# A change to a kernel

A Trainium2 kernel in raw Bass. Each change is traced through the code before it is run; then its result is given, and at the end why.

## The inputs

From the reference program:

~~~python
D_MODEL = 1024
BATCH = 1
SEQ = 1024
DEPTH = 2
SSM_HEADS = 16
SSM_HEAD_DIM = 64
SSM_INNER = SSM_HEADS * SSM_HEAD_DIM
SSM_GROUPS = 2
SSM_STATE = 128
SSM_CONV = 5
SSM_CHUNK = 128
SSM_XBC = SSM_INNER + 2 * SSM_GROUPS * SSM_STATE
POOL_WIDTH = D_MODEL
POOL_WINDOWS = (2, 4, 8, 16)
POOL_GROUP = POOL_WIDTH // len(POOL_WINDOWS)
EVEN_IN = SSM_INNER + SSM_XBC + 2 * SSM_HEADS + POOL_WIDTH
EVEN_MIX = SSM_INNER + POOL_WIDTH
ATT_HEADS = 8
ATT_HEAD_DIM = 64
ATT_BLOCK = 128
REL_BUCKETS = 32
REL_MAX_DIST = 128
FF = 2816
FF_CONV = 3
EPS = 1e-6
N_EVEN = (DEPTH + 1) // 2
N_ODD = DEPTH // 2
kernel_name = 'hybrid_ssd_pool_diffattn_encoder'
~~~

The reference program's inputs, by name, type and shape:

~~~text
x: float32 [1, 1024, 1024]
c: float32 [1, 1024]
norm_g: float32 [2, 4, 1024]
w_ada: float32 [2, 1024, 6144]
b_ada: float32 [2, 6144]
e_w_in: float32 [1, 1024, 3616]
e_conv_w: float32 [1, 5, 1536]
e_conv_b: float32 [1, 1536]
e_dt_bias: float32 [1, 2, 16]
e_a_log: float32 [1, 2, 16]
e_d_skip: float32 [1, 16]
e_ssm_norm: float32 [1, 1024]
e_pool_w: float32 [1, 4, 256, 256]
e_pool_scale: float32 [1, 1024]
e_w_out: float32 [1, 2048, 1024]
o_w_qkv: float32 [1, 1024, 3072]
o_lam_q1: float32 [1, 64]
o_lam_k1: float32 [1, 64]
o_lam_q2: float32 [1, 64]
o_lam_k2: float32 [1, 64]
o_subln: float32 [1, 128]
o_w_o: float32 [1, 1024, 1024]
rel_table: float32 [32, 8]
f_w_up: float32 [2, 1024, 5632]
f_conv_w: float32 [2, 3, 2816]
f_conv_b: float32 [2, 2816]
f_w_down: float32 [2, 2816, 1024]
~~~

## The kernel

This version passes the check below. Parts that the changes do not touch are left out, as marked.

~~~python
from contextlib import ExitStack
import numpy as np
import concourse.bass as bass
from concourse import mybir
P = 128
SEQ = 1024
D = 1024
KT = D // P
CH = SEQ // P
HALF = 512
SSM_HEADS, SSM_HEAD_DIM, SSM_GROUPS, SSM_STATE = 16, 64, 2, 128
HPG = SSM_HEADS // SSM_GROUPS
# ... lines 13 to 28 left out
U_DT, U_U, U_XS, U_Z = 0, 1, 9, 21
U_OUTB, U_OUTA = 29, 37
U_FFN0, U_ATT, U_WO, U_FFN1 = 45, 111, 135, 143
U_END = 209
ADA_START, ADA_XS, ADA_Z, ADA_END = 8, 24, 34, 48
ADA_PE, ADA_POOL, ADA_DVE = (0, 1, 4), (2, 6), (3, 5, 7)
ADA_IN_XS = (1, 1, 1, 1, 1, 0, 1, 1, 1, 1, 1, 0)
def build(nc, io, out):
    ctx = ExitStack()
    with ctx:
        base = (nc.sbuf_base + 31) // 32 * 32
        KB = 1024
        def at(name, kb, shape, dt=F32):
            return nc.alloc_sbuf_tensor_at(name, shape, dt, offset=base + int(kb * KB))
        def sem(name):
            return ctx.enter_context(nc.semaphore(name))
        X = at("x_res", 0, [P, KT, SEQ])
        Hh = at("h_hi", 32, [P, KT, SEQ], F32R)
        Hl = at("h_lo", 64, [P, KT, SEQ], F32R)
# ... lines 48 to 51 left out
        AR = 120
# ... lines 53 to 55 left out
        O = at("mix_out", AR + 49, [P, KT, SEQ])
# ... lines 57 to 61 left out
        xbc = at("xbc_T", AR, [P, 12, SEQ])
# ... lines 63 to 75 left out
        MS = AR + 82
        ident = at("ident", MS, [P, P])
        ones = at("ones", MS + 0.5, [P, P])
        par = at("params", MS + 1, [P, 4, P])
        mods = at("mods", MS + 3, [P, 96])
# ... lines 81 to 87 left out
        ada_r = [at("ada_part0", AR + 80.25, [P, 256]), at("ada_part1", MS + 4.25, [P, 256])]
        nlam = at("neg_lam", MS + 3.9375, [P, 8])
        NR = ADA_END - ADA_START
        pick = at("pick_row", MS + 5.25, [P, 2 * NR - 1])
# ... lines 92 to 95 left out
        pG = ctx.enter_context(nc.psum_tensor("psum_gemm", [P, 2, 1024], F32))
        pM = ctx.enter_context(nc.psum_tensor("psum_misc", [P, 2, 1024], F32))
        def scratch(name, shape):
            return nc.dram_tensor(name, shape, F32, kind="Internal").ap()
        z_dram = scratch("z_scratch", [KT, P, SEQ])
        yp_dram = scratch("yp_scratch", [KT, P, SEQ])
        acc_dram = scratch("acc_scratch", [KT, P, SEQ])
        o_dram = scratch("o_scratch", [ATT_HEADS, P, SEQ])
# ... lines 104 to 110 stand in the diff
        s_atl, s_lam, s_f, s_fc, s_fs = (sem("att_tables_loaded"), sem("lambda_steps"), sem("bias_rows_done"),
                                                  sem("bias_rows_copied"), sem("bias_saved"))
# ... lines 113 to 143 left out
        def load_unit(sp, u0, i, src):
            s, nk = u0 % 2, src.shape[1]
            if u0 >= 2:
                sp.wait_ge(s_lo, u0 - 1 + 2 * i)
            sp.dma_start(w_raw[:, s, :].rearrange("p (k c) -> p k c", k=nk), src).then_inc(s_loaded[s], 16)
        def split_hi(act, u0, i=0):
            s = u0 % 2
            act.wait_ge(s_loaded[s], 16 * (u0 // 2 + 1) + 16 * i)
            if u0 >= 2:
                act.wait_ge(s_used, u0 - 1 + 2 * i)
            act.activation(w_hi[:, s], w_raw[:, s], ACT.Copy).then_inc(s_hi, 1)
        def split_lo(dve, u0, i=0):
            s = u0 % 2
            dve.wait_ge(s_hi, u0 + 1 + 2 * i)
            dve.tensor_tensor(w_lo[:, s], w_raw[:, s], w_hi[:, s].bitcast(F32), ALU.subtract).then_inc(s_lo, 1)
        def gemm_tile(pe, u0, ps, nk=KT, cw=P, m=0, rh=None, rl=None, k_wait=None, ks=None):
            s = u0 % 2
            for k in ks or range(nk):
                if k_wait:
                    k_wait(k)
                wh = w_hi[:, s, k * cw + m * P:k * cw + m * P + P]
                wl = w_lo[:, s, k * cw + m * P:k * cw + m * P + P]
                for n in range(2):
                    o, c = ps[:, n * HALF:(n + 1) * HALF], slice(n * HALF, (n + 1) * HALF)
                    pe.matmul(o, wh, rh[:, k, c], start=(k == 0), stop=False)
                    pe.matmul(o, wh, rl[:, k, c], start=False, stop=False)
                for n in range(2):
                    o, c = ps[:, n * HALF:(n + 1) * HALF], slice(n * HALF, (n + 1) * HALF)
                    last = pe.matmul(o, wl, rh[:, k, c], start=False, stop=(k == nk - 1))
            return last
        phases = {}
        def barrier(eng, who):
            phases[who] = phases.get(who, 0) + 1
            eng.drain().then_inc(s_phase, 1)
            eng.wait_ge(s_phase, 4 * phases[who])
# ... lines 179 to 201 left out
        def sums_pe(pe, tile, first=True, last=True):
            for c in range(CH):
                mm = pe.matmul(pM[:, 1, c:c + 1], tile[:, c * P:(c + 1) * P], ones[:, 0:1],
# ... lines 205 to 228 left out
        def shift_pe(pe, e, u, x):
            s = (u + x) % 2
            pe.wait_ge(s_lo, u + x + 1)
            for w in (w_hi, w_lo):
                for k in range(KT):
                    mm = pe.matmul(pG[:, 0, 2 * x:2 * x + 2], w[:, s, k * P:(k + 1) * P],
# ... lines 235 to 243 left out
        def unnormed_pe(pe, e, dst):
            n = e // 2 - 1
            pe.wait_ge(s_wf, 32 * (n + 1))
            def unit(k, x):
                for h in range(2):
                    c = slice(h * HALF, (h + 1) * HALF)
                    mm = pe.matmul(dst(x)[:, c], w_f[:, x, k * P:(k + 1) * P], Hf[:, k, c], start=(k == 0), stop=(k == KT - 1))
# ... lines 251 to 267 left out
        def residual(who, eng, e, g, a=None, u=None):
# ... lines 269 to 302 left out
        def norm(who, eng, e, src, a, b, between=None, after_first=None):
# ... lines 304 to 447 left out
        def sp_program(sp):
# ... lines 449 to 469 left out
            for n in range(2):
                sp.dma_start(xin[:, :, n * HALF:(n + 1) * HALF],
                             io["x"][0].rearrange("(c p) d -> p c d", p=P)[:, :, n * HALF:(n + 1) * HALF]
# ... lines 473 to 486 left out
            for u in range(0, U_OUTB):
                if u + 3 < U_OUTB:
                    load_unit(sp, u + 3, 0, unit_src(w_in, 0, 8, in_cols(u + 3), P))
                elif u + 3 < U_OUTB + 2:
# ... lines 491 to 496 stand in the diff
                with sp.Fori(0, n // 2) as i:
                    for s in range(2):
                        load_unit(sp, u0 + s, i, src(2 * i + s))
            pairs(U_OUTB + 2, 6, lambda j: unit_src(w_out, 8, 8, (j + 2) * P, P))
# ... lines 501 to 503 left out
            for v in range(3 * ATT_HEADS):
                if v == 2:
                    load_first(sp, 4, U_ATT, [unit_src(wq, 0, 8, c * P, P) for c in (8, 0)])
                if v == 4:
                    sp.wait_ge(s_resV, res_v(4, KT - 1))
                    sp.dma_start(x_dram.rearrange("k p s -> p k s"), X[:]).then_inc(s_xsp, 16)
                h, j = v // 3, v % 3
# ... lines 511 to 517 stand in the diff
            ffn_stream(sp, 1, U_FFN1)
        def ffn_stream(sp, layer, u0):
# ... lines 520 to 532 left out
            with sp.Fori(0, 4) as i:
                for j in range(12):
                    u = u0 + 18 + j
                    s = u % 2
                    sp.wait_ge(s_lo, u - 1 + 12 * i)
# ... lines 538 to 543 left out
        def setup_pool(pool):
            pool.memset(ident[:], 0.0).then_inc(s_ident, 1)
# ... lines 546 to 551 left out
            pool.memset(pick[:, NR - 1:NR], 1.0).then_inc(s_ident, 1)
# ... lines 553 to 754 left out
        def inproj_dve(dve):
# ... lines 756 to 765 left out
            for j in range(8):
# ... lines 767 to 780 left out
                dve.scalar_tensor_tensor(pg[:, s], w[:, s, 8:8 + SEQ], 1.0 / POOL_WINDOWS[g],
                                         up[:, s, 8:8 + SEQ], ALU.mult, ALU.subtract).then_inc(s_pg, 1)
                for b in ada_of(u)[1 if j >= 4 else 2:]:
                    ada_dve(dve, b)
            for j in range(12):
# ... lines 786 to 788 left out
                for k in range(1, 5):
                    if k > 1:
                        dve.wait_ge(s_cch, 3 * j + k - 1)
                    dve.scalar_tensor_tensor(ca[:, s], cp[:, s, k:k + SEQ], par[:, 1, P_CW + k * 12 + j:P_CW + k * 12 + j + 1],
                                             ca[:, s], ALU.mult, ALU.add).then_inc(s_cch if k < 4 else s_conv, 1)
# ... lines 794 to 800 left out
            dve.tensor_copy(ada_r[1][0:NR, :], pM[0:NR, 1, 512:768]).then_inc(s_mods, 1)
        def inproj_pool(pool):
# ... lines 803 to 823 left out
            for j in range(8):
                u = U_Z + j
                pool.wait_ge(s_evin[u % 2], u // 2 + 1)
                pool.dma_start(z_dram[j], cp[:, j % 2, 0:SEQ]).then_inc(s_zs[j % 2], 16)
# ... lines 828 to 831 left out
        def yp_save(pool, n):
            for m in range(2):
                pool.wait_ge(s_ype, 4 * n + 2 * m + 2)
                pool.dma_start(yp_dram[2 * (3 - n) + m], (ca, tb)[n == 3][:, m, 0:SEQ]).then_inc(s_dts if n == 3 else s_yps[m], 16)
        s_ypl = [sem("o_loaded_first"), sem("o_loaded_rest")]
        LOAD_A = 3
        def load_tiles(pool, dst, dram, n=KT):
# ... lines 839 to 854 stand in the diff
                gemm_tile(pe, u0 + s, pG[:, s], rh=Hh, rl=Hl, k_wait=k_wait if i is first else None
                          ).then_inc(s_used, 1)
            first = 0
            body(first, 0)
            body(first, 1)
            with pe.Fori(1, 4) as i:
# ... lines 861 to 888 stand in the diff
                for h in range(2):
                    if (l, h) != (0, 0):
                        scale_coef(dve, l, h)
                    gate_coef(dve, l, h)
            def shift(n):
                o = SHIFTS[n][0] * 48 + SHIFTS[n][1] * 8
                return mods[:, o:o + 8]
            for n in range(len(SHIFTS)):
                dve.tensor_copy(bhl[:, n, :, 0], shift(n)).then_inc(s_small, 1)
# ... lines 898 to 912 stand in the diff
        mask = at("mask", AR + 65, [P, 2, P])
        maskR = at("mask_r", AR + 66, [P, 2, P], F32R)
# ... lines 915 to 924 left out
        offE = at("off_decay", AR + 79, [P, CH, 32])
# ... lines 926 to 928 left out
        aS = at("a_S", 72, [P, CH, 32])
        csS = at("cs_S", 73, [P, CH, 32])
# ... lines 931 to 941 stand in the diff
        s_sp, s_spe, s_cs2, s_csc = (sem("softplus_steps"), sem("softplus_exp"),
                                                  sem("cumsum_done"), sem("cumsum_copied"))
# ... lines 944 to 948 left out
        s_xw, s_Sp, s_st, s_off, s_tmp, s_yacc = ([sem("xw0"), sem("xw1")], [sem("S0"), sem("S1")],
# ... lines 950 to 952 left out
        s_yt, s_yz = sem("y_transposed"), sem("y_gated")
# ... lines 954 to 956 left out
        def ssd1_pool(pool):
# ... lines 958 to 981 left out
            pool.tensor_copy(identR[:], ident[:]).then_inc(s_sc, 1)
# ... lines 983 to 985 left out
        def ssd1_pe(pe):
# ... lines 987 to 1013 left out
            for g in range(2):
                for c in range(CH):
                    cc = slice(c * P, (c + 1) * P)
                    last = pe.matmul(pM[:, g, cc], xbc[:, 8 + g, cc], xbc[:, 10 + g, cc], start=True, stop=True)
                last.then_inc(s_bt, 1)
            pe.wait_ge(s_csc, 2)
            for c in range(CH):
                last = pe.transpose(pG[0:32, 1, c * P:(c + 1) * P], csS[:, c], ident[:])
            last.then_inc(s_cs2, 1)
# ... lines 1023 to 1028 stand in the diff
                    act.activation(sp_[:, 2], sp_[:, 1], ACT.Exp, scale=-1.0).then_inc(s_spe, 1)
                    act.activation(alog[:], alog[:], ACT.Exp).then_inc(s_spe, 1)
            act.wait_ge(s_csc, 7)
            act.activation(offE[:], arg[:, 0], ACT.Exp).then_inc(s_ex, 1)
            act.activation(w0[:], arg[:, 1], ACT.Exp).then_inc(s_ex, 1)
            act.activation(dec[:], totS[:], ACT.Exp).then_inc(s_ex, 1)
            for g in range(2):
                act.wait_ge(s_bt, g + 3)
                act.activation(Gm[:, g], pM[:, g], ACT.Copy)
            act.wait_ge(s_cs2, 2)
            act.activation(T2[0:32, :], pG[0:32, 1], ACT.Copy).then_inc(s_T2h, 1)
        def ssd1_dve(dve):
# ... lines 1041 to 1067 left out
            for h in range(2):
                dve.tensor_copy(BS[:, 4 * h:4 * h + 4].rearrange("p c n -> p (c n)"), pM[:, h]).then_inc(s_bc, 1)
# ... lines 1070 to 1078 left out
            dve.tensor_tensor(arg[:, 0, :, b], totS[:, :, b], csS[:, :, b], ALU.subtract).then_inc(s_csc, 1)
            dve.tensor_tensor(arg[:, 1, :, f], totS[:, :, f], csS[:, :, f], ALU.subtract).then_inc(s_csc, 1)
# ... lines 1081 to 1086 left out
            dve.tensor_tensor(T2[32:64, :], pG[0:32, 1], T2[0:32, :].bitcast(F32), ALU.subtract).then_inc(s_T2l, 1)
# ... lines 1088 to 1114 left out
        def diag_act(act):
            for h in range(SSM_HEADS):
                for d in range(2):
# ... lines 1118 to 1120 left out
                    for c in range(CH):
                        last = act.activation(E_[:, h % 2, d, c * P:(c + 1) * P], pG[:, d, c * P:(c + 1) * P], ACT.Exp,
                                              bias=csb[:, c, 16 * d + h:16 * d + h + 1])
                    last.then_inc(s_exp, 1)
        def by_chunk(ap):
            return ap.rearrange("p (c q) -> p c q", c=CH)
# ... lines 1127 to 1132 stand in the diff
            for h in range(SSM_HEADS):
                pool.wait_ge(s_exp, 2 * h + 1)
                e = by_chunk(E_[:, h % 2, 0])
                pool.tensor_tensor(e, e, dt_of(0, h), ALU.mult).then_inc(s_xd, 1)
        def diag_dve(dve):
            def evac(h):
                dve.wait_ge(s_y, h + 1)
                ps = pM[:, (h % 4) // 2, (h % 2) * HALF:(h % 2) * HALF + HALF].rearrange("p (c q) -> p c q", c=CH)
                dve.scalar_tensor_tensor(yS[:, :, h * 64:(h + 1) * 64], xS[:, :, h * 64:(h + 1) * 64],
                                         dskip[:, h:h + 1], ps, ALU.mult, ALU.add).then_inc(s_yev, 1)
            for h in range(SSM_HEADS):
                dve.wait_ge(s_exp, 2 * h + 2)
                e = by_chunk(E_[:, h % 2, 1])
# ... lines 1146 to 1150 left out
                dve.tensor_tensor(E_[:, h % 2, 1], E_[:, h % 2, 1], E_[:, h % 2, 0], ALU.add).then_inc(s_sum, 1)
# ... lines 1152 to 1154 left out
                dve.tensor_tensor(W_[:, h % 4], E_[:, h % 2, 1], Gm[:, h // HPG], ALU.mult).then_inc(s_M, 1)
            for h in range(SSM_HEADS - 4, SSM_HEADS):
                evac(h)
        def heads_of(t, c, d):
# ... lines 1159 to 1182 stand in the diff
                c = t if d == 0 else CH - 1 - t
                pool.wait_ge(s_tmp[d], t)
                if n[0]:
# ... lines 1186 to 1191 stand in the diff
                    if t >= 1:
                        pool.wait_ge(s_Sp[d], t)
                    pool.tensor_tensor(as_heads(xw[:, d]), as_heads(xS[:, c]), heads_of(wS, c, d), ALU.mult
# ... lines 1195 to 1211 stand in the diff
                        dve.tensor_tensor(as_heads(st[:, d]), as_heads(st[:, d]), heads_of(dec, c, d), ALU.mult
# ... lines 1213 to 1224 stand in the diff
            for j in range(KT):
                if j >= 2:
                    pe.wait_ge(s_yz, j - 1)
                for c in range(CH):
                    last = pe.transpose(pG[:, j % 2, c * P:(c + 1) * P], yS[:, c, j * P:(j + 1) * P], ident[:])
# ... lines 1230 to 1232 left out
        def gate_dve(dve):
            for j in range(KT):
# ... lines 1235 to 1241 stand in the diff
        acc_in = at("acc_in", AR, [P, KT, SEQ])
        def outa_pe(pe):
            gemm8_pe(pe, U_OUTA, s_eva, normed(pe, 1))
        def outa_act(act):
            def ready(j):
                act.wait_ge(s_used, U_OUTA + j + 1)
                split_hi(act, U_OUTA + j + 2)
                act.wait_ge(s_eva, j + 1)
            o_squares_act(act, 2, ready)
        def outa_dve(dve):
            dve.wait_ge(s_acl, 16)
            for j in range(8):
                dve.wait_ge(s_used, U_OUTA + j + 1)
                dve.tensor_tensor(O[:, j], pG[:, j % 2], acc_in[:, j], ALU.add).then_inc(s_eva, 1)
                split_lo(dve, U_OUTA + j + 2)
                if j:
# ... lines 1258 to 1263 stand in the diff
        gc = at("gate_act", AR + 36.25, [P, SEQ])
        s_gev, s_vev, s_dev = sem("gate_evacuated"), sem("gated"), [sem("down_evacuated0"), sem("down_evacuated1")]
# ... lines 1266 to 1273 left out
        def ffn_pe(pe, L, u0):
            def up(t, uu, i):
                n = 22 * L + t
                pe.wait_ge(s_lo, uu + 1 + 12 * i)
                pe.wait_ge(s_gev, n + 1 + 4 * i)
                gemm_tile(pe, uu, pG[:, 0], rh=Hh, rl=Hl).then_inc(s_used, 1)
                pe.wait_ge(s_lo, uu + 2 + 12 * i)
                pe.wait_ge(s_vev, n + 1 + 4 * i)
                gemm_tile(pe, uu + 1, pG[:, 1], rh=Hh, rl=Hl).then_inc(s_used, 1)
            def down(j, uu, i, nk, cw, base_t, base_up):
                nm = cw // P
                pe.wait_ge(s_lo, uu + 1 + 12 * i)
                for m in range(nm):
                    t = j * nm + m
                    pe.wait_ge(s_dev[t % 2], 24 * L + (base_t + t) // 2 + 1 + 4 * i)
                    kw = (lambda k: pe.wait_ge(s_al, 22 * L + base_up + k + 1 + 4 * i)) if t == 0 else None
                    last = gemm_tile(pe, uu, pM[:, t % 2], nk, cw, m, act_h, act_l, kw)
                    last.then_inc(s_used if m == nm - 1 else s_dn, 1)
# ... lines 1292 to 1296 left out
            pe.wait_ge(s_lo, u0 + 4)
            ready = normed(pe, 3 + 4 * L)
            for step in range(KT + LAG):
                for x in range(2):
# ... lines 1301 to 1307 left out
                    mm = gemm_tile(pe, u0 + 2 + x, pG[:, x], rh=Hh, rl=Hl, ks=(k,))
                    if k == KT - 1:
                        mm.then_inc(s_used, 1)
# ... lines 1311 to 1321 left out
        def ffn_next_act(act, u, i=0):
            s = u % 2
            act.wait_ge(s_loaded[s], 16 * (u // 2 + 1) + 96 * i)
            act.wait_ge(s_used, u - 1 + 12 * i)
            act.activation(w_hi[:, s], w_raw[:, s], ACT.Copy).then_inc(s_hi, 1)
# ... lines 1327 to 1329 left out
        def ffn_first_act(act, L, u0):
            act.wait_ge(s_init, 8 + 2 * (L + 1))
            act.wait_ge(s_pair, KT * (2 * L + 1))
            act.activation(gp[:, 1:1 + SEQ], pG[:, 0], ACT.Copy).then_inc(s_gev, 1)
            act.activation(v_raw[:], pG[:, 1], ACT.Copy).then_inc(s_raw, 1)
# ... lines 1335 to 1388 left out
        def ffn_dve(dve, L, u0):
            def up(t, slot, uu, i, first=False):
# ... lines 1391 to 1402 left out
                dve.tensor_scalar(gc[:], gp[:, 0:SEQ], cw[:, ds(P_FCW + t + 4 * i, 1)],
                                  par[:, 2, ds(P_FCB + n + 4 * i, 1)], ALU.mult, ALU.add).then_inc(s_fch, 1)
                dve.wait_ge(s_fch, 2 * n + 1 + 8 * i)
                dve.scalar_tensor_tensor(gc[:], gp[:, 1:1 + SEQ], cw[:, ds(P_FCW + 22 + t + 4 * i, 1)], gc[:],
                                         ALU.mult, ALU.add).then_inc(s_fch, 1)
                dve.wait_ge(s_fch, 2 * n + 2 + 8 * i)
                dve.scalar_tensor_tensor(gc[:], gp[:, 2:2 + SEQ], cw[:, ds(P_FCW + 44 + t + 4 * i, 1)], gc[:],
                                         ALU.mult, ALU.add).then_inc(s_fconv, 1)
# ... lines 1411 to 1415 left out
                if first:
                    dve.scalar_tensor_tensor(gc[:], v_raw[:], c_in[:, 1:2], gc[:], ALU.add, ALU.mult).then_inc(s_vev, 1)
                    ffn_next_dve(dve, u0 + 5)
                else:
                    dve.wait_ge(s_used, uu + 2 + 12 * i)
# ... lines 1421 to 1424 left out
                dve.tensor_tensor(act_l[:, slot], gc[:], act_h[:, slot].bitcast(F32), ALU.subtract).then_inc(s_al, 1)
            def down(j, uu, i, cw, base_t, base_dn, squares=False):
                nm = cw // P
                for m in range(nm):
                    t = j * nm + m
                    if m == nm - 1:
                        dve.wait_ge(s_used, uu + 1 + 12 * i)
                    else:
                        dve.wait_ge(s_dn, 26 * L + base_dn + j * (nm - 1) + m + 1 + 4 * i)
                    if base_dn:
                        dve.wait_ge(s_dev[t % 2], 24 * L + (base_t + t) // 2 + 1 + 4 * i)
                        dve.tensor_tensor(O[:, t], O[:, t], pM[:, t % 2], ALU.add).then_inc(s_dev[t % 2], 1)
                    else:
                        dve.tensor_copy(O[:, t], pM[:, t % 2]).then_inc(s_dev[t % 2], 1)
# ... lines 1439 to 1475 left out
        o_ss = at("o_squares", AR + 80.75, [P, 2, 8])
        o_sd = at("o_std", AR + 80.8125, [P, 2, 8])
# ... lines 1478 to 1485 stand in the diff
        s_strip2 = [sem("strip_loaded0"), sem("strip_loaded1")]
        s_qk, s_add, s_pe, s_r, s_a = (sem("scores_done"), sem("bias_added"), sem("probs_done"), sem("ratio_steps"),
# ... lines 1488 to 1510 left out
        def group_done(eng, h, j, n):
            if n == 0:
                eng.wait_ge(s_half, 3 * h + j - 1)
            else:
                eng.wait_ge(s_used, U_ATT + 3 * h + j + 1)
        def mms_pe(pe, h, j, n, i0, i1):
# ... lines 1517 to 1519 left out
            for i in range(i0, i1):
                k, x = i // 3, i % 3
                w = (w_hi, w_hi, w_lo)[x][:, s, k * P:(k + 1) * P]
                mm = pe.matmul(ps, w, (Hh, Hl, Hh)[x][:, k, c], start=(i == 0), stop=(i == 23))
            if i1 == 24:
                mm.then_inc(s_half if n == 0 else s_used, 1)
# ... lines 1526 to 1531 left out
        def att_first_act(act):
            act.wait_ge(s_pair, 2 * KT)
            for j in range(2):
                act.activation(t_kq[j][:], pG[:, 1 - j], ACT.Copy, scale=(1.0, -ATT_DH ** -0.5)[j]).then_inc(s_raw, 1)
        def att_first_dve(dve):
            for j in range(2):
                dve.wait_ge(s_raw, 1 + j + 1)
                dve.tensor_tensor(t_kq[j][:], t_kq[j][:], pM[:, 1], ALU.mult).then_inc(s_small, 1)
# ... lines 1540 to 1544 left out
        def att_pe(pe):
# ... lines 1546 to 1548 left out
            def piece(lo, hi):
                while lo < hi:
# ... lines 1551 to 1553 left out
                    if i0 == 0:
                        if n == 0:
                            pe.wait_ge(s_lo, U_ATT + 3 * h + j + 1)
# ... lines 1557 to 1564 left out
            def scores(g):
# ... lines 1566 to 1572 left out
                for n in range(2):
                    for x, (q, k) in enumerate(((qh, kh), (ql, kh), (qh, kl))):
                        for m in range(2):
                            r = slice(64 * m, 64 * m + 64)
                            mm = pe.matmul(pM[:, m, n * HALF:(n + 1) * HALF], q[r, b * P:(b + 1) * P],
# ... lines 1578 to 1580 left out
            def step(src, done, reader, value):
                if last_T[0]:
                    pe.wait_ge(*last_T[0])
                for c in range(CH):
                    mm = pe.transpose(pG[:, 1, c * P:(c + 1) * P], src(c), ident[:])
                mm.then_inc(done, 1)
                last_T[0] = (reader, value)
            def av(g):
# ... lines 1589 to 1594 left out
                for c in range(CH):
                    pe.matmul(o, aT[:, i, 0, c], v_hl[:, h % 2, c], start=(c == 0), stop=False, skip_group_check=True)
                    mm = pe.matmul(o[:, 0:P], aT[:, i, 1, c], v_hl[:, h % 2, c, 0], start=False, stop=(c == CH - 1),
# ... lines 1598 to 1605 left out
            pe.wait_ge(s_lo, U_ATT + 3)
# ... lines 1607 to 1632 left out
        def att_act(act):
# ... lines 1634 to 1638 left out
            def v_copy(h, n):
# ... lines 1640 to 1644 left out
                act.activation(v_t[:, n * HALF:(n + 1) * HALF], bank(h, 2, n), ACT.Copy).then_inc(s_vt, 1)
            def next_w(u):
                act.wait_ge(s_used, u - 1)
# ... lines 1648 to 1655 left out
            def a_hi(g):
# ... lines 1657 to 1659 left out
                act.activation(aT[:, g % 2, 0], pG[:, 1].rearrange("p (c q) -> p c q", c=CH), ACT.Copy).then_inc(s_aTh, 1)
            def o_part(g):
# ... lines 1662 to 1665 left out
                act.activation(o_p[:, i], pG[:, 0, 256 * i + P:256 * i + 2 * P], ACT.Copy, scale=inv[:, g % 8, 0:1]
# ... lines 1667 to 1672 left out
                act.wait_ge(s_osq, CH * (h + 1))
                act.activation(o_sd[:, h % 2], o_ss[:, h % 2], ACT.Sqrt, bias=eps[:, 0:1], scale=1.0 / P).then_inc(s_osd, 1)
# ... lines 1675 to 1681 stand in the diff
                act.wait_ge(s_oT, h + 1)
                act.activation(v_t[:], pG[:, 1], ACT.Copy, scale=nlam[:, 4:5]).then_inc(s_oe, 1)
# ... lines 1684 to 1692 left out
            for g in range(-1, NB):
# ... lines 1694 to 1698 left out
                elif e:
# ... lines 1700 to 1720 left out
        def o_hi(act, k):
            act.wait_ge(s_ord[k == 6], 16)
            act.activation(Hh[:, k], o_raw[:, k], ACT.Copy).then_inc(s_oh, 1)
        def att_dve(dve):
            def kq_lo(h, j, n):
# ... lines 1726 to 1728 left out
                dve.scalar_tensor_tensor(qk[h % 2][i + 1][:, c], bank(h, j, n), (1.0, -ATT_DH ** -0.5)[j],
                                         qk[h % 2][i][:, c].bitcast(F32), ALU.mult, ALU.subtract).then_inc(s_kql, 1)
# ... lines 1731 to 1808 left out
        def att_pool(pool):
# ... lines 1810 to 1817 left out
            for h in range(ATT_HEADS):
# ... lines 1819 to 1828 left out
                if h == 5:
                    pool.wait_ge(s_used, U_WO)
# ... lines 1831 to 1835 left out
        LAST = ATT_HEADS - 1
        def wo_pe(pe):
            pe.wait_ge(s_add, 2 * NB)
            def unit(j, ks):
                if ks[0] == 0:
                    pe.wait_ge(s_lo, U_WO + j + 1)
                    if j >= 2:
                        pe.wait_ge(s_eva, 8 + j - 1)
                return gemm_tile(pe, U_WO + j, pM[:, j % 2], rh=Hh, rl=Hl, ks=ks,
                                 k_wait=(lambda k: pe.wait_ge(s_ol, KT + k + 1)) if j == 0 else None)
# ... lines 1846 to 1848 left out
            for c in range(CH):
                mm = pe.transpose(pG[:, 1, c * P:(c + 1) * P], o_t[:, LAST % 2, c], ident[:])
            mm.then_inc(s_oT, 1)
            unit(0, range(LAST, KT)).then_inc(s_used, 1)
            for j in range(1, 8):
                unit(j, range(KT)).then_inc(s_used, 1)
        def wo_act(act):
            act.wait_ge(s_oT, ATT_HEADS)
            act.activation(Hh[:, LAST], pG[:, 1], ACT.Copy, scale=nlam[:, 4:5]).then_inc(s_oh, 1)
            def ready(j):
                act.wait_ge(s_used, U_WO + j + 1)
# ... lines 1860 to 1862 left out
        def wo_dve(dve):
            dve.wait_ge(s_oh, 2 * KT)
            dve.scalar_tensor_tensor(Hl[:, LAST], pG[:, 1], nlam[:, 4:5], Hh[:, LAST].bitcast(F32), ALU.mult, ALU.subtract
                                     ).then_inc(s_ol, 1)
            for j in range(8):
                dve.wait_ge(s_used, U_WO + j + 1)
                dve.tensor_copy(O[:, j], pM[:, j % 2]).then_inc(s_eva, 1)
# ... lines 1870 to 1882 left out
        def out_act(act):
            for j in range(KT):
                act.wait_ge(s_xT, KT + j + 1)
                act.activation(ost[:, :, j * P:(j + 1) * P], pG[:, j % 2].rearrange("p (c q) -> p c q", c=CH), ACT.Copy
# ... lines 1887 to 1893 left out
        def program(who, e):
            def do(fs):
                if fs.get(who):
                    fs[who](e)
            do(dict(pool=setup_pool, pe=setup_pe, act=setup_act, dve=setup_dve))
            norm(who, e, 0, X, a_of(0), mod_of(0, 0),
# ... lines 1900 to 1919 stand in the diff
            norm(who, e, 3, X, a_of(2), mod_of(0, 3),
                 after_first=dict(act=lambda e: ffn_first_act(e, 0, U_FFN0)).get(who))
            do(dict(pe=lambda e: ffn_pe(e, 0, U_FFN0), act=lambda e: ffn_act(e, 0, U_FFN0),
                    dve=lambda e: ffn_dve(e, 0, U_FFN0)))
            residual(who, e, 4, lambda k: coef[:, 3, k:k + 1], a_of(4), U_ATT)
            do(dict(pe=att_first_pe))
            do(dict(act=att_early_act, dve=att_early_dve))
            norm(who, e, 5, X, a_of(4), mod_of(1, 0), after_first=dict(act=att_first_act, dve=att_first_dve).get(who))
# ... lines 1928 to 1934 stand in the diff
            do(dict(pe=lambda e: ffn_first_pe(e, 1, U_FFN1)))
            do(dict(act=lambda e: ffn_early_act(e, 1, U_FFN1), dve=lambda e: ffn_first_dve(e, 1, U_FFN1)))
            norm(who, e, 7, X, a_of(6), mod_of(1, 3),
                 after_first=dict(act=lambda e: ffn_first_act(e, 1, U_FFN1)).get(who))
            do(dict(pe=lambda e: ffn_pe(e, 1, U_FFN1), act=lambda e: ffn_act(e, 1, U_FFN1),
                    dve=lambda e: ffn_dve(e, 1, U_FFN1)))
            residual(who, e, 8, lambda k: coef[:, 7, k:k + 1])
            do(dict(pe=out_pe, act=out_act))
# ... lines 1943 to 1988 left out
~~~

## The check

Each version is built for the chip and then run in the instruction-level simulator with its race detector on. The run must end, and the outputs must be finite and agree with the reference within bounds. A version can fail by a data race, a semaphore race, a deadlock, NaN or inf, wrong values, a read of memory that it has not written, or a refusal by the build. The simulator fills memory that was never written with NaN and refuses most reads of bytes that still belong to an earlier tile.

## Change 1, to the kernel above

~~~diff
--- before.py
+++ after.py
@@ -104,7 +104,10 @@
         dt_dram = scratch("dt_scratch", [32, SEQ])
         f_dram = scratch("bias_scratch", [ATT_HEADS, 2048])
         skew_dram = scratch("skew_scratch", [ATT_HEADS, P, STRIP])
+        x_dram = scratch("x_scratch", [KT, P, SEQ])
         s_phase = sem("phase_done")
+        s_xsp = sem("x_moved")
+        X_OUT, X_BACK = 64, 80
         s_loaded = [sem("w_loaded0"), sem("w_loaded1")]
         s_hi, s_lo, s_used = sem("w_hi_done"), sem("w_lo_done"), sem("w_used")
         s_par, s_xin = sem("params_loaded"), [sem("x_loaded0"), sem("x_loaded1")]
@@ -491,6 +494,9 @@
                     load_unit(sp, u + 3, 0, unit_src(w_out, 8, 8, (u + 3 - U_OUTB) * P, P))
                 for b in ada_of(u + 1) if u + 1 < U_OUTB else ():
                     ada_load(sp, b)
+                if U_XS <= u + 1 < U_Z and not ADA_IN_XS[u + 1 - U_XS]:
+                    q = (u + 1 - U_XS) // 3 * 2
+                    sp.dma_start(x_dram[q:q + 2].rearrange("k p s -> p k s"), X[:, q:q + 2]).then_inc(s_xsp, 16)
             stream_rest(sp)
         def stream_rest(sp):
             def pairs(u0, n, src):
@@ -511,7 +517,7 @@
                 load_unit(sp, U_ATT + v, 0, unit_src(wq, 0, 8, (h + 8 * (1, 0, 2)[j]) * P, P))
             for j in range(8):
                 if j == 4:
-                    sp.wait_ge(s_xsp, 16)
+                    sp.wait_ge(s_xsp, X_BACK + 16)
                     sp.wait_ge(s_ol, 2 * KT)
                     sp.dma_start(X[:], x_dram.rearrange("k p s -> p k s")).then_inc(s_xsp, 16)
                 load_unit(sp, U_WO + j, 0, unit_src(io["o_w_o"][0], 0, 8, j * P, P))
@@ -839,16 +845,7 @@
             for part, (k0, k1) in enumerate(((0, LOAD_A), (LOAD_A, n))):
                 pool.dma_start(dst[:, k0:k1], dram[k0:k1].rearrange("k p s -> p k s")).then_inc(s_ypl[part], 16)
         s_oh, s_ol = sem("split_hi_done"), sem("split_lo_done")
-        s_evb, s_accs = sem("outb_evacuated"), [sem("acc_saved0"), sem("acc_saved1")]
-        def split_O_act(act, n):
-            for k in range(KT):
-                if k in (0, LOAD_A):
-                    act.wait_ge(s_ypl[k > 0], 16 * (n + 1))
-                act.activation(Hh[:, k], O[:, k], ACT.Copy).then_inc(s_oh, 1)
-        def split_O_dve(dve, n):
-            for k in range(KT):
-                dve.wait_ge(s_oh, KT * n + k + 1)
-                dve.tensor_tensor(Hl[:, k], O[:, k], Hh[:, k].bitcast(F32), ALU.subtract).then_inc(s_ol, 1)
+        s_evb, s_accs = sem("outb_evacuated"), sem("acc_saved")
         def gemm8_pe(pe, u0, ev, k_wait=None):
             def body(i, s):
                 pe.wait_ge(s_lo, u0 + s + 1 + 2 * i)
@@ -861,28 +858,15 @@
                 for s in range(2):
                     pe.wait_ge(ev, s - 1 + 2 * i)
                     body(i, s)
-        def outb_pe(pe):
-            gemm8_pe(pe, U_OUTB, s_evb, lambda k: pe.wait_ge(s_ol, k + 1))
+        def mods_pe(pe):
             pe.wait_ge(s_mods, 2)
             for m in range(2):
-                mm = pe.transpose(pM[:, 0, m * NR:(m + 1) * NR], ada_r[1][0:NR, m * P:(m + 1) * P], ident[0:NR, 0:NR])
+                mm = pe.transpose(pM[:, 1, m * NR:(m + 1) * NR], ada_r[1][0:NR, m * P:(m + 1) * P], ident[0:NR, 0:NR])
             mm.then_inc(s_red, 1)
-        def outb_act(act):
-            split_O_act(act, 0)
-            act.wait_ge(s_ol, KT)
-            for j in range(8):
-                act.wait_ge(s_used, U_OUTB + j + 1)
-                if j >= 2:
-                    act.wait_ge(s_accs[j % 2], 16 * (j // 2))
-                act.activation(O[:, j % 2], pG[:, j % 2], ACT.Copy).then_inc(s_evb, 1)
-                split_hi(act, U_OUTB + j + 2)
-        def outb_dve(dve):
-            split_O_dve(dve, 0)
-            for j in range(8):
-                split_lo(dve, U_OUTB + j + 2)
+        def mods_dve(dve):
             dve.wait_ge(s_red, ADA_END + 1)
             for m in range(2):
-                dve.tensor_tensor(mods[:, 16:96].rearrange("p (r m) -> p r m", m=2)[:, :, m], pM[:, 0, m * NR:(m + 1) * NR],
+                dve.tensor_tensor(mods[:, 16:96].rearrange("p (r m) -> p r m", m=2)[:, :, m], pM[:, 1, m * NR:(m + 1) * NR],
                                   par[:, 0, 16:96].rearrange("p (r m) -> p r m", m=2)[:, :, m], ALU.add).then_inc(s_mods, 1)
             dve.wait_ge(s_mods, 4)
             for l in range(2):
@@ -898,15 +882,8 @@
             dve.wait_ge(s_small, 8 + len(SHIFTS))
             for n in range(len(SHIFTS)):
                 dve.tensor_tensor(bhl[:, n, :, 1], shift(n), bhl[:, n, :, 0].bitcast(F32), ALU.subtract).then_inc(s_small, 1)
-        def outb_pool(pool):
-            load_tiles(pool, O, yp_dram)
-            for j in range(8):
-                pool.wait_ge(s_evb, j + 1)
-                pool.dma_start(acc_dram[j], O[:, j % 2]).then_inc(s_accs[j % 2], 16)
-            for s in range(2):
-                pool.wait_ge(s_accs[s], 64)
-        xS = at("x_S", 32, [P, CH, 1024])
-        yS = at("y_S", 64, [P, CH, 1024])
+        xS = at("x_S", 0, [P, CH, 1024])
+        yS = at("y_S", AR, [P, CH, 1024])
         BS = at("B_S", AR + 48, [P, CH, 256])
         Gm = at("G_scores", AR + 56, [P, 2, SEQ])
         tri = at("tri", AR + 64, [P, 2, P])
@@ -931,11 +908,14 @@
         totS = at("tot_S", 74, [P, CH, 32])
         arg = at("exp_args", 75, [P, 2, CH, 32])
         w0 = at("w0", 77, [P, CH, 32])
-        E_ = at("decays", AR, [P, 2, 2, SEQ])
-        W_ = at("chunk_weights", AR + 16, [P, 4, SEQ])
-        xw = at("x_w", AR, [P, 2, 1024])
-        tmp = at("off_tmp", AR + 8, [P, 2, 1024])
-        st = at("state", AR + 16, [P, 2, 1024])
+        E_ = at("decays", 32, [P, 2, 2, SEQ])
+        W_ = at("chunk_weights", 48, [P, 4, SEQ])
+        xw = at("x_w", AR + 32, [P, 2, 1024])
+        tmp = at("off_tmp", AR + 56, [P, 2, 1024])
+        st = at("state", AR + 68, [P, 2, 1024])
+        yp_in = at("yp_in", 64, [P, KT, SEQ])
+        zT = at("z_T", 0, [P, KT, SEQ])
+        acc_o = at("acc_out", AR + 64, [P, SEQ])
         s_sdl, s_sc = sem("ssd_loaded"), sem("ssd_consts")
         s_xst, s_xsc = [sem("xs_T0"), sem("xs_T1")], [sem("xs_copied0"), sem("xs_copied1")]
         s_bt, s_bc = sem("B_transposed"), sem("B_copied")
@@ -1023,6 +1003,8 @@
         def ssd1_act(act):
             for c in range(CH):
                 act.wait_ge(s_xst[c % 2], c // 2 + 1)
+                if c == 0:
+                    act.wait_ge(s_xsp, X_OUT)
                 act.activation(xS[:, c], pG[:, c % 2], ACT.Copy).then_inc(s_xsc[c % 2], 1)
                 if c == 4:
                     act.wait_ge(s_sp, 2)
@@ -1127,6 +1109,7 @@
         def dt_of(d, h):
             return dtS[:, :, 16 * d + h:16 * d + h + 1].to_broadcast([P, CH, P])
         def diag_pool(pool):
+            load_tiles(pool, yp_in, yp_dram)
             pool.wait_ge(s_fs, 16)
             skew = bass.AP(tensor=f_dram.tensor, offset=P - 1, ap=[[2048, ATT_HEADS], [-1, P], [1, STRIP]])
             pool.dma_start(skew_dram, skew).then_inc(s_fs, 16)
@@ -1159,24 +1142,54 @@
             return t[:, c, 16 * d:16 * d + 16].rearrange("p (h o) -> p h o", o=1).to_broadcast([P, 16, 64])
         def as_heads(ap):
             return ap.rearrange("p (h q) -> p h q", h=16)
+        def outb_ps(j):
+            return (pM, pG)[j % 2][:, 1]
         def off_pe(pe):
+            def outb_half(j, part):
+                u = U_OUTB + j
+                if part == 0:
+                    pe.wait_ge(s_lo, u + 1)
+                    if j >= 2:
+                        pe.wait_ge(s_evb, j - 1)
+                kw = (lambda k: pe.wait_ge(s_ol, k + 1)) if j == 0 else None
+                mm = gemm_tile(pe, u, outb_ps(j), rh=Hh, rl=Hl, ks=range(4 * part, 4 * part + 4), k_wait=kw)
+                if part == 1:
+                    mm.then_inc(s_used, 1)
             for t in range(CH):
                 for d in range(2):
                     c = t if d == 0 else CH - 1 - t
                     if t >= 1:
                         pe.wait_ge(s_st[d], t)
-                        if t >= 2:
-                            pe.wait_ge(s_tmp[d], t - 1)
+                        if d:
+                            pe.wait_ge(s_tmp[0], t)
+                        elif t >= 2:
+                            pe.wait_ge(s_tmp[1], t - 1)
                         for g in range(2):
-                            last = pe.matmul(pM[:, d, g * HALF:(g + 1) * HALF], xbc[:, 10 + g, c * P:(c + 1) * P],
+                            last = pe.matmul(pM[:, 0, g * HALF:(g + 1) * HALF], xbc[:, 10 + g, c * P:(c + 1) * P],
                                              st[:, d, g * HALF:(g + 1) * HALF], start=True, stop=True)
                         last.then_inc(s_off[d], 1)
                     if t < CH - 1:
                         pe.wait_ge(s_xw[d], t + 1)
+                        if d:
+                            pe.wait_ge(s_st[0], t + 1)
+                        elif t:
+                            pe.wait_ge(s_st[1], t)
                         for g in range(2):
-                            last = pe.matmul(pG[:, d, g * HALF:(g + 1) * HALF], BS[:, c, g * P:(g + 1) * P],
+                            last = pe.matmul(pG[:, 0, g * HALF:(g + 1) * HALF], BS[:, c, g * P:(g + 1) * P],
                                              xw[:, d, g * HALF:(g + 1) * HALF], start=True, stop=True)
                         last.then_inc(s_Sp[d], 1)
+                    outb_half(t, d)
+        def off_act(act):
+            for k in range(KT):
+                if k in (0, LOAD_A):
+                    act.wait_ge(s_ypl[k > 0], 16)
+                act.activation(Hh[:, k], yp_in[:, k], ACT.Copy).then_inc(s_oh, 1)
+            for j in range(8):
+                act.wait_ge(s_used, U_OUTB + j + 1)
+                split_hi(act, U_OUTB + j + 2)
+                if j:
+                    act.wait_ge(s_accs, 16 * j)
+                act.activation(acc_o[:], outb_ps(j), ACT.Copy).then_inc(s_evb, 1)
         def off_pool(pool):
             n = [0]
             def acc(t, d):
@@ -1186,6 +1199,9 @@
                     pool.wait_ge(s_yacc, n[0])
                 pool.tensor_tensor(yS[:, c], yS[:, c], tmp[:, d], ALU.add).then_inc(s_yacc, 1)
                 n[0] += 1
+            def acc_save(j):
+                pool.wait_ge(s_evb, j + 1)
+                pool.dma_start(acc_dram[j], acc_o[:]).then_inc(s_accs, 16)
             for t in range(CH - 1):
                 for d in range(2):
                     c = t if d == 0 else CH - 1 - t
@@ -1195,17 +1211,30 @@
                                        ).then_inc(s_xw[d], 1)
                     if t >= 1:
                         acc(t, d)
+                if t >= 1:
+                    acc_save(t - 1)
+            pool.wait_ge(s_xw[0], CH - 1)
+            pool.wait_ge(s_xw[1], CH - 1)
+            load_tiles(pool, zT, z_dram)
+            acc_save(CH - 2)
             for d in range(2):
                 acc(CH - 1, d)
+            acc_save(CH - 1)
+            pool.wait_ge(s_accs, 128)
         def off_dve(dve):
+            for k in range(KT):
+                dve.wait_ge(s_oh, k + 1)
+                dve.tensor_tensor(Hl[:, k], yp_in[:, k], Hh[:, k].bitcast(F32), ALU.subtract).then_inc(s_ol, 1)
             for t in range(CH):
                 for d in range(2):
                     c = t if d == 0 else CH - 1 - t
+                    if d and t:
+                        split_lo(dve, U_OUTB + t + 1)
                     if t >= 1:
                         dve.wait_ge(s_off[d], t)
                         if t >= 2:
                             dve.wait_ge(s_yacc, 2 * (t - 2) + d + 1)
-                        dve.tensor_tensor(as_heads(tmp[:, d]), as_heads(pM[:, d]), heads_of(offE, c, d), ALU.mult
+                        dve.tensor_tensor(as_heads(tmp[:, d]), as_heads(pM[:, 0]), heads_of(offE, c, d), ALU.mult
                                           ).then_inc(s_tmp[d], 1)
                     if 1 <= t < CH - 1:
                         dve.wait_ge(s_st[d], t)
@@ -1213,12 +1242,11 @@
                                           ).then_inc(s_std2[d], 1)
                         dve.wait_ge(s_std2[d], t)
                         dve.wait_ge(s_Sp[d], t + 1)
-                        dve.tensor_tensor(st[:, d], st[:, d], pG[:, d], ALU.add).then_inc(s_st[d], 1)
+                        dve.tensor_tensor(st[:, d], st[:, d], pG[:, 0], ALU.add).then_inc(s_st[d], 1)
                     elif t == 0:
                         dve.wait_ge(s_Sp[d], 1)
-                        dve.tensor_copy(st[:, d], pG[:, d]).then_inc(s_st[d], 1)
-        def gate_pool(pool):
-            load_tiles(pool, xS, z_dram)
+                        dve.tensor_copy(st[:, d], pG[:, 0]).then_inc(s_st[d], 1)
+            split_lo(dve, U_OUTB + CH + 1)
         def gate_act(act):
             o_squares_act(act, 1, lambda k: act.wait_ge(s_yz, k + 1))
         def gate_pe(pe):
@@ -1235,7 +1263,7 @@
                 if j in (0, LOAD_A):
                     dve.wait_ge(s_ypl[j > 0], 32)
                 dve.wait_ge(s_yt, j + 1)
-                dve.tensor_tensor(O[:, j], pG[:, j % 2], xS[:, j], ALU.mult).then_inc(s_yz, 1)
+                dve.tensor_tensor(O[:, j], pG[:, j % 2], zT[:, j], ALU.mult).then_inc(s_yz, 1)
                 if j >= 2:
                     o_square_dve(dve, 1, j - 1)
             o_square_dve(dve, 1, KT - 1)
@@ -1258,6 +1286,7 @@
                     o_square_dve(dve, 2, j)
         def outa_pool(pool):
             pool.dma_start(acc_in[:], acc_dram.rearrange("k p s -> p k s")).then_inc(s_acl, 16)
+            pool.dma_start(X[:], x_dram.rearrange("k p s -> p k s")).then_inc(s_xsp, 16)
         act_h = at("ffn_act_hi", AR, [P, 4, SEQ], F32R)
         act_l = at("ffn_act_lo", AR + 16, [P, 4, SEQ], F32R)
         gp = at("gate_in", AR + 32, [P, SEQ + 2])
@@ -1478,8 +1507,6 @@
         o_rs = at("o_rstd", AR + 80.875, [P, 2, 8])
         v_hl = at("v_split", 16, [P, 2, CH, 2, P], F32R)
         o_raw = at("o_raw", 64, [P, KT, SEQ])
-        x_dram = scratch("x_scratch", [KT, P, SEQ])
-        s_xsp = sem("x_moved")
         s_half = sem("qkv_first_half")
         s_kqh, s_kql, s_vt = sem("kq_hi_done"), sem("kq_lo_done"), sem("v_copied")
         s_vT, s_vh, s_vl = sem("v_transposed"), sem("v_hi_done"), sem("v_lo_done")
@@ -1675,7 +1702,7 @@
             def v_hi(h):
                 act.wait_ge(s_vT, h + 1)
                 if h == 0:
-                    act.wait_ge(s_xsp, 16)
+                    act.wait_ge(s_xsp, X_BACK + 16)
                 act.activation(v_hl[:, h % 2, :, 0], pG[:, 1].rearrange("p (c e) -> p c e", c=CH), ACT.Copy
                                ).then_inc(s_vh, 1)
             def o_copy(h):
@@ -1900,20 +1927,20 @@
                  dict(pool=None, pe=ada_first_pe, act=first_split_act, dve=first_mods_dve)[who])
             do(dict(pool=inproj_pool, pe=inproj_pe, act=inproj_act, dve=inproj_dve))
             barrier(e, who)
-            do(dict(pool=outb_pool, pe=outb_pe, act=outb_act, dve=outb_dve))
-            barrier(e, who)
+            do(dict(pe=mods_pe, dve=mods_dve))
             do(dict(pool=ssd1_pool, pe=ssd1_pe, act=ssd1_act, dve=ssd1_dve))
             barrier(e, who)
             do(dict(pool=diag_pool, pe=diag_pe, act=diag_act, dve=diag_dve))
             barrier(e, who)
-            do(dict(pool=off_pool, pe=off_pe, dve=off_dve))
+            do(dict(pool=off_pool, pe=off_pe, act=off_act, dve=off_dve))
             barrier(e, who)
-            do(dict(pool=gate_pool, pe=gate_pe, act=gate_act, dve=gate_dve))
+            do(dict(pe=gate_pe, act=gate_act, dve=gate_dve))
             barrier(e, who)
             norm(who, e, 1, O, lambda k: par[:, 0, P_SSMN + k:P_SSMN + k + 1], None)
             do(dict(pool=outa_pool, pe=outa_pe, act=outa_act, dve=outa_dve))
             if who == "dve":
                 ffn_pads_dve(e, 0)
+                e.wait_ge(s_xsp, X_BACK)
             residual(who, e, 2, lambda k: coef[:, 1, k:k + 1], a_of(2), U_FFN0)
             do(dict(pe=lambda e: ffn_first_pe(e, 0, U_FFN0)))
             do(dict(act=lambda e: ffn_early_act(e, 0, U_FFN0), dve=lambda e: ffn_first_dve(e, 0, U_FFN0)))
@@ -1928,7 +1955,7 @@
             do(dict(pool=att_pool, pe=att_pe, act=att_act, dve=att_dve))
             do(dict(pe=wo_pe, act=wo_act, dve=wo_dve))
             if who == "dve":
-                e.wait_ge(s_xsp, 32)
+                e.wait_ge(s_xsp, X_BACK + 32)
             if who == "dve":
                 ffn_pads_dve(e, 1)
             residual(who, e, 6, lambda k: coef[:, 5, k:k + 1], a_of(6), U_FFN1)
~~~

### Trace

1. Hunks in order.
- `x_dram` and `s_xsp` are declared early, with `X_OUT, X_BACK = 64, 80`.
- `sp_program` saves pairs of X tiles to `x_dram` during the in-projection.
- The attention wait in the stream becomes `X_BACK + 16`.
- `split_O_act` and `split_O_dve` are removed, and `s_accs` becomes one semaphore.
- The outb phase shrinks to `mods_pe`/`mods_dve` on pM[:, 1].
- `xS` moves to 0 KiB (over X) and `yS` to AR.
- `E_` moves to 32, `W_` to 48, `xw` to AR+32, `tmp` to AR+56 and `st` to AR+68. New names are `yp_in` at 64, `zT` at 0 and `acc_o` at AR+64.
- `ssd1_act` waits `s_xsp >= X_OUT`.
- `diag_pool` loads `yp_in`.
- The off phase interleaves the outb gemm, with banks pM[:,0]/pG[:,0] for off and pM[:,1]/pG[:,1] for outb. `off_act` is new, and pool saves acc and loads `zT`.
- The gate reads `zT`. `outa_pool` reloads X, and dve waits `X_BACK` before residual 2.
- `v_hi` and the wait before residual 6 get shifted counts.

2. Save of X. The condition is `if U_XS <= u + 1 < U_Z and not ADA_IN_XS[u + 1 - U_XS]`, with U_XS = 9 and U_Z = 21, so the index u+1-9 runs 0..11. The loop is `for u in range(0, U_OUTB)`, u = 0..28, and covers u = 8..19 once each.
- First trip, u=8: index 0, entry 1, no DMA.
- u=9..12: indices 1..4, entries 1, no DMA.
- u=13: index 5, entry 0, q = 5//3*2 = 2, so X[:, 2:4] is saved.
- u=14..18: indices 6..10, entries 1, no DMA.
- u=19: index 11, entry 0, q = 11//3*2 = 6, so X[:, 6:8] is saved.

The printed tuple is `(1, 1, 1, 1, 1, 0, 1, 1, 1, 1, 1, 0)`, which has ten ones and two zeros.

3. Does that count agree with the threshold? Each DMA adds 16, so `s_xsp` reaches 32. `X_OUT` is 64, which would need four DMAs, at indices 2, 5, 8 and 11. Is the tuple changed elsewhere? No hunk touches it. Its ten ones match `ADA_XS, ADA_Z = 24, 34`, ten ada blocks, so it is the passing code's tuple and agrees with that use. Tiles 0, 1, 4 and 5 are never written to `x_dram` here.

4. Can another increment of `s_xsp` supply the missing 32? The name stands in these incrementing places: the new save, the save at `v == 4`, the reload at `j == 4`, and the reload in `outa_pool`. In the version before, the waits were 16 and 32, met by the `v == 4` save and the `j == 4` reload, so no unseen line of the old code had an increment to spare that this version would count on. The three other places lie later than ssd1:
- `outa_pool` comes after pool passes the barriers that follow ssd1, and each needs act's drain (`s_phase` at 4 per phase).
- The SP save at `v == 4` waits `s_resV` for residual 4, and follows the streams for `U_OUTA` and the FFN, whose `load_unit` waits `s_lo`.

None can precede act's wait.

5. The wait itself is in `ssd1_act`: at c = 0, `act.wait_ge(s_xst[0], 1)`, then `if c == 0: act.wait_ge(s_xsp, X_OUT)`. With the value at 32 the Scalar queue stops before writing xS[:, 0]. `s_xsc[0]` stays 0, and act never reaches its barrier. Pool, PE and DVE then wait for `s_phase` or for act's copies. This stop does not depend on timing: the index arithmetic fixes it.

6. Is the partial save ordered after the writes of X? At u=13, SP has passed `load_unit` for unit 16, which waits `s_lo >= 15`, a Vector increment after unit 14's split, well past the first norm. No race is seen. The DMA reads SBUF and writes DRAM with `k p s -> p k s` on the DRAM side, partition leading in SBUF, which is legal.

7. Anything that fails earlier? Between the in-projection barrier and the stop stand `mods_pe` and `mods_dve`. The copy `ada_r[1][0:NR, :]` from pM[0:NR, 1, 512:768] increments `s_mods`, and PE waits 2 before transposing into pM[:, 1, 0:80]. DVE reads after `s_red >= ADA_END + 1`. The next PE users of pM[:, 1] in ssd1 are the B transposes, read by `BS` copies, and the scores. The waits ahead of the first of them are in lines left out, so whether PE can write pM[:, 1] while DVE still adds mods is open. The printed Scalar copies for c = 0 and c = 1 read pG, so the first ssd1 PE work need not touch the mods columns.

8. Build legality. `yp_in` 64..96 and `zT` 0..32 sit inside the old Hl and X ranges; `acc_o` is AR+64..68. Nothing grows. Operands of `as_heads(pM[:, 0])` have the shape of the old form, with one PSUM input. `acc_o` goes PSUM to SBUF to DRAM, which the Trainium skill's PSUM page requires, as DMA cannot touch PSUM.

9. The off phase, briefly. pM[:, 0] is shared by both directions. For d=1 PE waits `s_tmp[0] >= t`, and for d=0 at t>=2 `s_tmp[1] >= t-1`; both are the previous reader's counts. pG[:, 0]: d=1 waits `s_st[0] >= t+1`, d=0 `s_st[1] >= t`, again the previous reader. outb uses bank pair 1, and j>=2 waits `s_evb >= j-1`, the evacuation of j-2. `acc_o` reuse at j waits `s_accs >= 16*j`, all prior saves. Hl is written in place over `yp_in` after `s_oh >= k+1`, once act has read that tile. `zT` over xS waits `s_xw` at 7 for both directions, the last xS readers. These close.

10. Later counts. dve's `X_BACK` = 80 would be met by 64+16, but the real sum would be 48, so even without the first stop this wait would hang too.

11. Weighing. The certain fault is `s_xsp` stopping at 32 against a wait for 64 in `ssd1_act`, reached on every schedule before any output. The open matter of pM[:, 1] in step 7 is only possible and rests on unseen lines. The forecast is a hang of the Scalar engine at its first xS copy, with the other engines stuck behind it.

Verdict before the run: it deadlocks (chance of passing: 4 in 100).

### Result

The version deadlocked.

~~~text
DeadlockException: Deadlock detected!
simulate(): machine quiescent with 54 timeline(s) still parked — deadlock:
  core 0 I-13198: parked on SemWait { wait: SyncWait { sync_type: semaphore, id: 101, ant_name: Some("x_moved"), wait_mode: sem_ge_imm, wait_value: Some(64), wait_reg: None }, receive_overhead_ns: 8 }
  core 0 I-16594: parked on SemWait { wait: SyncWait { sync_type: semaphore, id: 181, ant_name: Some("B_transposed"), wait_mode: sem_ge_imm, wait_value: Some(1), wait_reg: None }, receive_overhead_ns: 7 }
[cut]
~~~

## Trying a fix

Steps 2, 3 and 5 found this: I-13198 is the Scalar wait on `x_moved` for `X_OUT` = 64, which two saves bring to 32. A repair must save all four tile pairs; lowering the threshold would leave tiles 0, 1, 4 and 5 unsaved.

~~~diff
--- before.py
+++ after.py
@@ -495,5 +495,5 @@
                 for b in ada_of(u + 1) if u + 1 < U_OUTB else ():
                     ada_load(sp, b)
-                if U_XS <= u + 1 < U_Z and not ADA_IN_XS[u + 1 - U_XS]:
+                if U_XS <= u + 1 < U_Z and (u + 1 - U_XS) % 3 == 2:
                     q = (u + 1 - U_XS) // 3 * 2
                     sp.dma_start(x_dram[q:q + 2].rearrange("k p s -> p k s"), X[:, q:q + 2]).then_inc(s_xsp, 16)
~~~

Indices 2, 5, 8 and 11 now give q = 0, 2, 4, 6, so eight tiles are saved and `s_xsp` reaches 64; the reload brings 80, the later save 96 and the last reload 112, matching every wait. The earliest new save follows a wait for `s_lo` at 12, likely well past the first norm. The remaining risk is what the stop hid, above all the order on pM[:, 1] and memory overlaps in left-out lines. Chance of passing: 88 in 100.

The patched version stopped with an error in the simulator.

~~~text
RuntimeError: Attempt to update semaphore #101 x_moved in software dma but it must start at 0 and instead its value is 64
~~~

### A second try, on top of the first

The first fault is gone: `x_moved` now reaches 64. The run shows another one that it hid. The message names semaphore #101 `x_moved`, at 64, when a software DMA, one issued from Pool, first updates it; such a semaphore must start at 0. The four saves come from SP, 4 * 16 = 64, and the line that change 1 added to `outa_pool` reloads X from the Pool queue with `.then_inc(s_xsp, 16)`. Before the change every printed increment of it came from SP. The reload therefore has to count on a semaphore of its own, on which Vector waits for 16 before residual 2. Without its 16, `s_xsp` goes 64, 80, 96, so `X_BACK` becomes 64. Sharing `s_acl` instead would let the first reload's wait be met by a mixture of two DMAs.

~~~diff
--- before.py
+++ after.py
@@ -107,6 +107,6 @@
         x_dram = scratch("x_scratch", [KT, P, SEQ])
         s_phase = sem("phase_done")
-        s_xsp = sem("x_moved")
-        X_OUT, X_BACK = 64, 80
+        s_xsp, s_xrl = sem("x_moved"), sem("x_reloaded")
+        X_OUT, X_BACK = 64, 64
         s_loaded = [sem("w_loaded0"), sem("w_loaded1")]
         s_hi, s_lo, s_used = sem("w_hi_done"), sem("w_lo_done"), sem("w_used")
@@ -1287,5 +1287,5 @@
         def outa_pool(pool):
             pool.dma_start(acc_in[:], acc_dram.rearrange("k p s -> p k s")).then_inc(s_acl, 16)
-            pool.dma_start(X[:], x_dram.rearrange("k p s -> p k s")).then_inc(s_xsp, 16)
+            pool.dma_start(X[:], x_dram.rearrange("k p s -> p k s")).then_inc(s_xrl, 16)
         act_h = at("ffn_act_hi", AR, [P, 4, SEQ], F32R)
         act_l = at("ffn_act_lo", AR + 16, [P, 4, SEQ], F32R)
@@ -1941,5 +1941,5 @@
             if who == "dve":
                 ffn_pads_dve(e, 0)
-                e.wait_ge(s_xsp, X_BACK)
+                e.wait_ge(s_xrl, 16)
             residual(who, e, 2, lambda k: coef[:, 1, k:k + 1], a_of(2), U_FFN0)
             do(dict(pe=lambda e: ffn_first_pe(e, 0, U_FFN0)))
~~~

The new semaphore starts at 0 and only Pool raises it. SP alone raises `s_xsp`: the saves bring 64, the `v == 4` save 80 and the last reload 96, which equal the waits `X_OUT`, `X_BACK + 16` and `X_BACK + 32`. The semaphore total returns to the old one, as `s_accs` shrank by one. The run got as far as the reload of X, so what remains open lies in residual 2 and later, and in the final values. Chance of passing: 90 in 100.

The patched version passed the check.

The run confirms that four saves meet `X_OUT` and that a reload counted on `s_xrl` is accepted; the patched version was not run on a chip. The patch cures both faults: all eight tiles are saved, and Pool's DMA has a semaphore that starts at 0. It gives up nothing of the change but the semaphore that merging `s_accs` had saved. The two edits passed together; the second was not run without the first. Two sentences of the second try say too much. A semaphore of its own was one repair and not the only possible one, as the refusal concerns a software DMA and the saves from SP were accepted on `s_xsp`. The stopped run also left open the rest of the phase in which `outa_pool` stands, and not only residual 2 and later.

## Why change 1 failed

The deciding rule for the first fault is the code's own arithmetic: a wait above the sum of reachable increments never passes. Before the change X was saved whole by one DMA at `v == 4`, under no table, and the wait for it was 16.

A second fault stood behind it. A semaphore that a software DMA updates has to be 0 when the first such DMA uses it. The simulator enforces this, and the Trainium skill's page on DMA bandwidth and descriptors asks for one dedicated semaphore that is 0 at first DMA use. The reload in `outa_pool` was issued from Pool onto a semaphore that SP had already raised. Before the change both printed increments were SP's, so no software DMA met a count already raised.

A chip would hang on the first fault too, as the Trainium skill's page on debugging hangs lists unsatisfiable semaphore waits among the causes (not run).

The trace in hindsight. The forecast was right. Steps 2 and 3 decided it, step 4 ruled out other increments, and step 5 placed the stop where the message does. One clause of step 5 is false: "Pool, PE and DVE then wait for `s_phase` or for act's copies". The message shows a queue parked on "B_transposed" at 1, which is neither.

Step 7 left the mods columns of pM[:, 1] open because of left-out lines. The patched version keeps that code, so the simulator found no race there; for a chip this settles nothing.

Step 10 added up the increments but not the queues that issue them. It expected Vector to hang at `X_BACK`, yet the simulator refuses Pool's reload whenever `s_xsp` is above 0, at 32 as at 64. Correct counts alone would not have made this version pass.

To carry over. When DMAs are issued under a condition read from a table, run the index over the table, count the issues, and compare both the semaphore total with each wait constant and the slices with the whole buffer. Then list which queue issues each DMA on that semaphore: one from Pool needs a semaphore that is still 0 at its first use.
